# A change to a kernel

A Trainium2 kernel in raw Bass. Each change is traced through the code before it is run; then its result is given, and at the end why.

## The inputs

From the reference program:

~~~python
D_MODEL = 1024
BATCH = 1
SEQ = 512
DEPTH = 2
N_EVEN = (DEPTH + 1) // 2
N_ODD = DEPTH // 2
ALPHA = (2 * DEPTH) ** 0.25
BETA = (8 * DEPTH) ** -0.25
LN_EPS = 1e-5
MLSTM_HEADS = 4
RET_HEADS = 4
HEAD_DIM = D_MODEL // 8
MLSTM_W = MLSTM_HEADS * HEAD_DIM
RET_W = RET_HEADS * HEAD_DIM
CHUNK = 128
CONV_WIDTH = 4
IN0_SPLITS = (MLSTM_W, 2 * MLSTM_W, 3 * MLSTM_W, 4 * MLSTM_W,
              4 * MLSTM_W + MLSTM_HEADS, 4 * MLSTM_W + 2 * MLSTM_HEADS,
              4 * MLSTM_W + 2 * MLSTM_HEADS + RET_W,
              4 * MLSTM_W + 2 * MLSTM_HEADS + 2 * RET_W,
              4 * MLSTM_W + 2 * MLSTM_HEADS + 3 * RET_W)
IN0_COLS = 4 * MLSTM_W + 2 * MLSTM_HEADS + 4 * RET_W
DIL_HEADS = 8
DIL_DH = D_MODEL // 16
DIL_W = DIL_HEADS * DIL_DH
DIL_CONFIGS = ((128, 1), (512, 4), (2048, 16))
IN1_COLS = len(DIL_CONFIGS) * 3 * DIL_W
N_EXPERTS = 32
N_GROUPS = 4
EXPERTS_PER_GROUP = N_EXPERTS // N_GROUPS
TOP_K = 2
D_EXPERT = D_MODEL // 4
MOE_BLOCK = 128
def setup_inputs(seed: int = 0) -> dict:
    key = jax.random.key(seed)
    ks = jax.random.split(key, 18)
    f32 = jnp.float32
    def nrm(k, shape, scale):
        return jax.random.normal(k, shape, f32) * scale
    return {
        "x": nrm(ks[0], (BATCH, SEQ, D_MODEL), 1.0),
        "w_in_even": nrm(ks[1], (N_EVEN, D_MODEL, IN0_COLS), D_MODEL ** -0.5),
        "i_bias": nrm(ks[2], (N_EVEN, MLSTM_HEADS), 0.1),
        "f_bias": jnp.linspace(3.0, 6.0, MLSTM_HEADS)[None] + nrm(ks[3], (N_EVEN, MLSTM_HEADS), 0.1),
        "conv_w": nrm(ks[4], (N_EVEN, CONV_WIDTH, 2 * MLSTM_W), CONV_WIDTH ** -0.5),
        "conv_b": nrm(ks[5], (N_EVEN, 2 * MLSTM_W), 0.02),
        "mlstm_norm_g": 1.0 + nrm(ks[6], (N_EVEN, MLSTM_W), 0.02),
        "ret_norm_g": 1.0 + nrm(ks[7], (N_EVEN, RET_W), 0.02),
        "w_out_even": nrm(ks[8], (N_EVEN, MLSTM_W + RET_W, D_MODEL), (MLSTM_W + RET_W) ** -0.5 * BETA),
        "w_in_odd": nrm(ks[9], (N_ODD, D_MODEL, IN1_COLS), D_MODEL ** -0.5),
        "w_out_odd": nrm(ks[10], (N_ODD, DIL_W, D_MODEL), DIL_W ** -0.5 * BETA),
        "router_w": nrm(ks[11], (D_MODEL, N_EXPERTS), D_MODEL ** -0.5),
        "router_bias": nrm(ks[12], (N_EXPERTS,), 0.01),
        "w_gate": nrm(ks[13], (DEPTH, N_EXPERTS, D_MODEL, D_EXPERT), D_MODEL ** -0.5),
        "w_up": nrm(ks[14], (DEPTH, N_EXPERTS, D_MODEL, D_EXPERT), D_MODEL ** -0.5),
        "w_down": nrm(ks[15], (DEPTH, N_EXPERTS, D_EXPERT, D_MODEL), D_EXPERT ** -0.5 * BETA),
        "ln_g": 1.0 + nrm(ks[16], (DEPTH, 2, D_MODEL), 0.02),
        "ln_b": nrm(ks[17], (DEPTH, 2, D_MODEL), 0.02),
    }
def setup_inputs(seed=0):
    import zlib
    import numpy as np
    out = dict(_drawn_inputs(seed))
    spreads = {}
    factors = {'i_bias': 200.0, 'conv_b': 3.12, 'ret_norm_g': 3.468}
    for name, (base, spread) in spreads.items():
        noise = np.random.default_rng([zlib.crc32(name.encode()), seed]).standard_normal(out[name].shape)
        drawn = base * np.exp(spread * noise) if base else spread * noise
        out[name] = __import__('jax').numpy.asarray(drawn.astype(out[name].dtype))
    for name, factor in factors.items():
        out[name] = (out[name] * factor).astype(out[name].dtype)
    return out
~~~

## The kernel

This version passes the check below. Parts that the changes do not touch are left out, as marked.

~~~python
import concourse.bass as bass
from concourse import mybir
from contextlib import ExitStack, contextmanager
class Count:
    def __init__(self, eng, name="count"):
        self.eng, self.reg = eng, eng.alloc_register(name)
    def wait(self, sem, value, met):
        self.eng.reg_mov(self.reg, value)
        value = self.eng.snap(self.reg)
        self.eng.wait_ge(met, 1)
        self.eng.wait_ge(sem, value)
class Order:
    def __init__(self, eng, sem, count=None):
        self.eng, self.sem, self.n, self.loop = eng, sem, 0, None
        self.count = count or Count(eng)
    def __call__(self, ins, plain=False):
# ... lines 17 to 30 left out
def trunk(nc, x, w_in_even, i_bias, f_bias, conv_w, conv_b, mlstm_norm_g, ret_norm_g, w_out_even,
# ... lines 32 to 36 left out
    P = 128
    T, D = x.shape[1], x.shape[2]
    NT, KT = T // P, D // P
    HD = D // 8
    NH = 4
    VW = HD + 1
    DH = D // 16
    E, EG = w_gate.shape[1], 8
# ... lines 45 to 53 left out
    BIG = 1e30
# ... lines 55 to 62 left out
    with ctx:
        KB = 1024
        BASE = 20 * KB
# ... lines 66 to 68 left out
            def take(self, name, shape, dt):
                n = 1
                for s in shape[1:]:
                    n *= s
                n *= 2 if dt == bf16 else 4
                t = nc.alloc_sbuf_tensor_at(name, shape, dt, offset=self.at)
                self.at += (n + 31) // 32 * 32
                assert self.at <= self.end, name
                return t
        low = Zone(BASE - 4 * KB, KB)
        dst_hi = low.take("dst_hi", [P, 2, NT], f32)
# ... lines 80 to 86 stand in the diff
        mask = const.take("mask", [P, P], f32)
        near0 = const.take("near0", [P, 256], f32)
        before = const.take("before", [P, P], bf16)
        ones_bf = const.take("ones_bf", [P, P], bf16)
        rw = const.take("rw", [P, KT, E], f32)
        rb = const.take("rb", [P, E], f32)
        row128 = const.take("row128", [P, P], f32)
        thr = const.take("thr", [P, 8], f32)
# ... lines 95 to 101 left out
        rwg1 = Zone(const.at + KB, KB).take("rwg1", [P, KT, E], f32)
        sel4 = const.take("sel4", [4, NH, P], f32)
        cwr = Zone(const.at, 4 * KB).take("cwr", [5, D], f32)
        lngb_z = Zone(const.at, 8 * KB)
        aoh = lngb_z.take("aoh", [P, 8, P], bf16)
# ... lines 107 to 116 left out
        rstd = low.take("rstd", [P, 16], f32)
        nmr = low.take("nmr", [P, 16], f32)
        nwt = low.take("nwt", [P, 16], f32)
# ... lines 120 to 127 left out
        xt_hi = z.take("xt_hi", [P, KT, T], f32r)
        xt_lo = z.take("xt_lo", [P, KT, T], f32r)
# ... lines 130 to 143 left out
        wif_hi = pads.take("wif_hi", [P, KT, P], f32r)
        wif_lo = pads.take("wif_lo", [P, KT, P], f32r)
# ... lines 146 to 174 left out
        for i, at in enumerate((34, 82, 130)):
            z = Zone(BASE + at * KB, 48 * KB)
            wgu.append(z.take(f"wgu{i}", [P, 2, 2, KT, F], f32))
# ... lines 178 to 180 left out
        A = BASE + 178 * KB
        ht = Zone(A, 16 * KB).take("ht", [P, KT, T], f32)
        z = Zone(A, 16 * KB)
        xg = [z.take(f"xg{i}", [P, D], f32) for i in range(3)]
        xgt = z.take("xgt", [P, KT, P], f32)
# ... lines 186 to 189 left out
        sel = z.take("sel", [P, NT, E], f32)
        msel = z.take("msel", [P, NT, E], f32)
        m8g = z.take("m8g", [P, NT, 4, 8], f32)
        t1 = z.take("t1", [P, 2, NT, E], f32)
        cm = z.take("cm", [P, E, 8], f32)
        pos = z.take("pos", [P, NT, E], f32)
        far_pos = z.take("far_pos", [P, NT, E], f32)
        nb = z.take("nb", [P, E], f32)
# ... lines 198 to 203 stand in the diff
        gif = z.take("gif", [P, NT], f32)
        pen = z.take("pen", [P, NT, 4], f32)
        v8 = z.take("v8", [P, NT, 8], f32)
        i8 = z.take("i8", [P, NT, 8], u32)
        ef = z.take("ef", [P, 2, NT], f32)
        oh = z.take("oh", [P, 2, NT, E], f32)
        ohs = z.take("ohs", [P, NT, E], bf16)
        z = Zone(A + 24 * KB, 2 * KB)
        ga = z.take("ga", [P, 2, NT], f32)
        gd = z.take("gd", [P, NT], f32)
        ber = z.take("ber", [1, NOVER], f32)
        be = z.take("be", [1, 2 * TRIP + NOVER], i32)
        nif = z.take("nif", [1, 2], f32)
        ni = z.take("ni", [1, 1], i32)
# ... lines 218 to 224 stand in the diff
        sidx = [z.take(f"sidx{i}", [P, 1], i32) for i in range(2)]
        gidx = [z.take(f"gidx{i}", [P, 1], i32) for i in range(3)]
        z = Zone(20480 - 3 * KB, 3 * KB)
        sg = z.take("sg", [P, F], f32)
        hh = z.take("hh", [P, F], f32)
        htt = z.take("htt", [P, 2, P], f32)
        z = Zone(20480 - 3 * KB, 3 * KB)
        dg = [[z.take(f"dg{i}{b}", [P, P], f32) for b in range(2)] for i in range(2)]
# ... lines 233 to 239 left out
        wif = z.take("wif", [P, KT, 8], f32)
        bank = [ctx.enter_context(nc.psum_tensor(f"bank{i}", [P, 512], f32)) for i in range(8)]
        y_rows = [nc.dram_tensor(f"y_rows{i}", [2 * T, D], f32).ap() for i in range(2)]
        h_rows = [nc.dram_tensor(f"h_rows{i}", [T, D], f32).ap() for i in range(2)]
        def sem(name):
            return ctx.enter_context(nc.semaphore(name))
# ... lines 246 to 249 left out
        tile_out, stat_ready, n_ready = (sem(s) for s in ("out_tiles_done", "ln_stats_ready", "normed_ready"))
        rt_a, rt_d = sem("router_xt_act"), sem("router_xt_dve")
# ... lines 252 to 264 left out
        bank_done = sem("even_bank_done")
        kept = [sem(f"even_bank_kept{i}") for i in range(4)]
        mb_ps, mb_sb, uc_ps, uc_sb, en_sb = (sem(s) for s in
            ("m_rows_in_psum", "m_rows_ready", "u_cols_in_psum", "u_cols_ready", "exp_neg_m_ready"))
        s_ready, d_ready, pt_ready, o_ready = (sem(s) for s in
            ("scores_ready", "decay_ready", "weights_ready", "heads_out_ready"))
        mbd_ready, o_read, y_done = (sem(s) for s in
            ("masked_m_ready", "heads_out_read", "y_done"))
# ... lines 273 to 280 stand in the diff
        wgu_in = [[sem(f"gate_up_in{l}{i}") for i in range(3)] for l in range(2)]
        wd_in = [[sem(f"down_in{l}{i}") for i in range(3)] for l in range(2)]
        y_out = [[sem(f"rows_scattered{l}{i}") for i in range(2)] for l in range(2)]
        (xg_tr, xgt_a, xgt_d, gu_done, sg_ready, hh_ready, ht_tr, ht_sb, dn_done, ya_ready,
         yd_ready, idx_ready, moe_done) = (
            [sem(f"{s}{l}") for l in range(2)] for s in
            ("rows_turned", "xgt_ready_act", "xgt_ready_dve", "gate_up_done", "silu_ready",
             "hidden_ready", "hidden_transposed", "hidden_t_ready", "down_done", "y_ready_act",
# ... lines 289 to 323 left out
        def _(sp):
# ... lines 325 to 329 left out
            def load_ln(n):
# ... lines 331 to 334 left out
                for i, w in enumerate((ln_g, ln_b)):
                    sp.dma_start(lngb[:, i, :], w[n // 2, n % 2:n % 2 + 1, :].to_broadcast([P, D]))\
# ... lines 337 to 420 left out
        def _(pool):
# ... lines 422 to 426 left out
            link(pool.memset(ident[:, :], 0.0))
            pool.affine_select(out=ident[:, :], in_=ident[:, :], compare_op=ALU.not_equal, fill=1.0,
# ... lines 429 to 436 left out
            pool.memset(sel4[:, :, :], 0.0)
# ... lines 438 to 445 left out
            pool.iota(row128[:, :], pattern=[[1, P]], base=0, channel_multiplier=0, **exact)
# ... lines 447 to 449 left out
            pool.affine_select(out=mask[:, :], in_=mask[:, :], compare_op=ALU.is_ge, fill=BIG,
# ... lines 451 to 453 left out
            pool.affine_select(out=sel4[:, :, :], in_=sel4[:, :, :], compare_op=ALU.not_equal, fill=1.0,
                               base=0, pattern=[[-1, NH], [0, P]], channel_multiplier=1)
            pool.affine_select(out=dist[:, :], in_=dist[:, :], compare_op=ALU.is_ge, fill=BIG,
# ... lines 457 to 462 left out
            pool.dma_start(rw[:, :, :], router_w.rearrange("(p k) e -> p k e", p=P)).then_inc(rw_in, 16)
            for l in range(2):
                for i, w in enumerate((ln_g, ln_b)):
                    pool.dma_start(lnt[:, l, i, :], w[l, 0:1, :].rearrange("a (p k) -> p (a k)", p=P)).then_inc(lnt_in, 16)
            pool.dma_start(rb[:, :], router_bias.rearrange("(a e) -> a e", a=1).to_broadcast([P, E]))\
                .then_inc(rw_in, 16)
            pool.dma_start(gn[:, 0, :], mlstm_norm_g.to_broadcast([P, NH * HD])).then_inc(gn_in, 16)
            pool.dma_start(gn[:, 1, :], ret_norm_g.to_broadcast([P, NH * HD])).then_inc(gn_in, 16)
            for n in range(NH):
# ... lines 472 to 476 left out
                pool.tensor_tensor(mbd[:, :, :], mb[:, n, :].rearrange("p (j t) -> p j t", t=P),
                                   mask[:, None, :].to_broadcast([P, NT, P]), ALU.add).then_inc(mbd_ready, 1)
            def dispatch(l):
                def scatter(par, at):
                    pool.indirect_dma_start(
                        out=y_rows[l], out_offset=bass.IndirectOffsetOnAxis(ap=at, axis=0),
                        in_=yt[par][:, :], in_offset=None,
                        bounds_check=2 * T - 1, oob_is_err=False).then_inc(y_out[l][par], 16)
                def gather(s, at):
                    pool.indirect_dma_start(
                        out=xg[s][:, :], out_offset=None, in_=h_rows[l],
                        in_offset=bass.IndirectOffsetOnAxis(ap=at, axis=0),
                        bounds_check=T - 1, oob_is_err=False).then_inc(xg_in[l][s], 16)
                pool.wait_ge(aff_ready, l + 1)
                for s in range(3):
                    pool.memset(xg[s][:, :], 0.0).then_inc(xg_clear, 1)
                pool.wait_ge(xg_clear, 3 * l + 3)
                pool.wait_ge(rows_out, 16 * NT * (l + 1))
                pool.wait_ge(tb_ready, l + 1)
                for q in range(3):
                    gather(q, tok[:, q:q + 1])
                for q in range(NFIX):
                    pool.wait_ge(xg_tr[l], q + 1)
                    gather(q % 3, tok[:, q + 3:q + 4])
# ... lines 501 to 533 left out
        def _(act):
            link = Order(act, act_o)
            def split_xt(base, tiles):
                for k in tiles:
                    act.wait_ge(xt_ps, base + k + 1)
                    act.activation(xt_hi[:, k, :], bank[k][:, :], ACT.Copy).then_inc(xt_h, 1)
            def split_unit(u, slot):
                act.wait_ge(raw_in[slot], 16 * loads_of(u))
                act.wait_ge(unit_done, u + 1)
                act.activation(wh[slot][:, :, :], raw[slot][:, :, :], ACT.Copy).then_inc(w_hi, 1)
# ... lines 544 to 548 left out
            act.activation(wif_hi[:, :, 0:4], wif[:, :, 0:4], ACT.Copy)
            act.activation(wif_hi[:, :, 32:36], wif[:, :, 4:8], ACT.Copy).then_inc(gate_hi, 1)
# ... lines 551 to 555 left out
            def keep_bank(c, i):
                bank_ready(c, i)
                if c == 2:
                    ins = act.activation(og[:, 0, i, :], bank[i][:, :], ACT.Sigmoid)
                elif c == 7:
                    ins = act.activation(og[:, 1, i, :], bank[i][:, :], ACT.Silu)
                elif c in (3, 6):
                    ins = act.activation(v[:, c // 4, i, :, 0:HD], bank[i][:, :].rearrange("p (h e) -> p h e", e=HD),
                                         ACT.Copy)
                else:
                    ins = act.activation(qk[:, 1, c - 4, i, :], bank[i][:, :], ACT.Copy)
# ... lines 567 to 571 left out
            def decays(n):
# ... lines 573 to 579 left out
                for kb in range(NT):
                    u_s, left = uc[:, kb, n:n + 1], T - P * (kb + 1)
                    if left:
                        act.activation(dd[n % 2][:, OFF[kb] + P:OFF[kb] + P + left], mb[:, n, P * (kb + 1):T],
                                       ACT.Exp, scale=-1.0, bias=u_s)
                    ins = act.activation(dd[n % 2][:, OFF[kb]:OFF[kb] + P], mbd[:, kb, :],
                                         ACT.Exp, scale=-1.0, bias=u_s)
                ins.then_inc(d_ready, 1)
            def y_turned(n):
                act.wait_ge(xt_ps, KT + n + 1)
                dst = (yrt_hi if n >= NH else ymt_hi)[:, n % NH, :]
                act.activation(dst, bank[4 + n % NH][:, :], ACT.Copy).then_inc(xt_h, 1)
# ... lines 592 to 596 left out
            act.activation(ex[:, :], ex[:, :], ACT.Ln, bias=one[0:4, 0:1]).then_inc(gate_ln, 1)
            split_unit(4, 0)
            act.wait_ge(mb_ps, 1)
            for i in range(2):
                ins = act.activation(mb[:, i, :], bank[4 + i][:, :], ACT.Copy)
# ... lines 602 to 637 left out
            decays(7)
            split_unit(16, 0)
            for i in range(4):
                keep_bank(7, i)
            split_unit(17, 1)
            for n in range(NH, 2 * NH):
                y_turned(n)
            split_unit(18, 0)
# ... lines 646 to 672 stand in the diff
                    if not isinstance(q, int) or q:
                        act.wait_ge(gu_done[l], q)
                    for k in range(4):
                        ins = act.activation(xgt[:, k, :], bank[0][:, k * P:(k + 1) * P], ACT.Identity,
                                             scale=lnt[:, l, 0, k:k + 1], bias=lnt[:, l, 1, k:k + 1])
                    ins.then_inc(xgt_a[l], 1)
                def pair(q, par, first):
                    act.wait_ge(gu_done[l], q + 1)
# ... lines 681 to 687 left out
                    act.activation(htt[:, :, :], bank[4][:, 0:2 * P].rearrange("p (k t) -> p k t", t=P),
                                   ACT.Copy).then_inc(ht_sb[l], 1)
                    act.wait_ge(dn_done[l], q + 1)
                def keep_y(par):
                    act.activation(yt[par][:, 0:512], bank[5][:, :], ACT.Copy).then_inc(ya_ready[l], 1)
# ... lines 693 to 717 left out
            def keep_odd(c, i):
# ... lines 719 to 723 left out
                if o is None:
                    ins = act.activation(v3[:, 0, i, :], bank[i][:, :], ACT.Copy)
                elif g is None:
                    ins = act.activation(v3[:, 1:3, i, 256 * o:256 * (o + 1)],
                                         bank[i][:, :].rearrange("p (g c) -> p g c", g=2), ACT.Copy)
                elif g == 0:
                    ins = act.activation(kg0[:, 2 * o + i - 2, :], bank[i][:, :], ACT.Copy)
                else:
                    ins = act.activation(k12[:, 2 * o + i - 2, g - 1, :].rearrange("p (a j) -> p a j", a=4),
                                         perm(bank[i][:, :]), ACT.Copy)
                ins.then_inc(kept[i], 1)
            def exps(n):
                hp, t = divmod(n, NT)
                act.wait_ge(nm_ready, n + 1)
                for b in range(2):
                    s = sc[n % 2][b][:, (0 if t else P):T]
                    ins = act.activation(s, s, ACT.Exp, scale=SLOPES[2 * hp + b], bias=nm[:, n, b:b + 1],
                                         accum_out=dn[:, n, b:b + 1])
                ins.then_inc(p_ready, 1)
            def keep_weights(n):
# ... lines 744 to 748 left out
                act.activation(pts[hp // 3][0][:, T * t + lo:T * (t + 1)], bank[4 + 2 * (n % 2)][:, lo:T], ACT.Copy)\
                   .then_inc(pta, 1)
            def heads_hi(hp):
                act.wait_ge(o2_ready, hp + 1)
                act.activation(in_row_order(yo_hi[:, hp, :]), in_step_order(bank[3 if hp == 2 else 6][:, :]), ACT.Copy).then_inc(yh, 1)
# ... lines 754 to 792 left out
        def _(dve):
            link = Order(dve, dve_o)
            dve.sem_inc(w_lo, 2)
            def split_xt(base, tiles):
                for k in tiles:
                    dve.wait_ge(xt_h, base + k + 1)
                    dve.tensor_tensor(xt_lo[:, k, :], bank[k][:, :], xt_hi[:, k, :], ALU.subtract)\
                       .then_inc(xt_l, 1)
            def split_unit(u, slot):
                dve.wait_ge(w_hi, u + 1)
                dve.tensor_tensor(wl[slot][:, :, :], raw[slot][:, :, :], wh[slot][:, :, :], ALU.subtract)\
                   .then_inc(w_lo, 1)
            def rsqrt(var, n, at=0):
                y, w, s = rstd[:, at:at + n], nwt[:, at:at + n], nmr[:, at:at + n]
                link(dve.tensor_scalar(s, var, EPS, None, ALU.add))
                link(dve.tensor_scalar(y.bitcast(i32), s.bitcast(i32), -0.5, 1597463007.0, ALU.mult, ALU.add))
                for _ in range(3):
                    link(dve.scalar_tensor_tensor(w, y, -0.5, y, ALU.mult, ALU.mult))
                    link(dve.tensor_tensor(w, w, s, ALU.mult))
# ... lines 812 to 817 stand in the diff
                link(dve.scalar_tensor_tensor(dst_lo[:, :, :], dst_hi[:, :, :], -64.0, dst_of[:, :, :], ALU.mult, ALU.add))
            for u in range(2):
                split_xt(0, range(4 * u, 4 * u + 4))
                split_unit(u, u)
            dve.wait_ge(gate_hi, 1)
            for c, row in ((0, 0), (4, 32)):
                ins = dve.tensor_tensor(wif_lo[:, :, row:row + 4], wif[:, :, c:c + 4], wif_hi[:, :, row:row + 4],
                                        ALU.subtract)
# ... lines 826 to 836 left out
            def gate_scan():
                dve.wait_ge(gate_ln, 1)
                link(dve.scalar_tensor_tensor(zf[:, :], mrow[:, :], 0.0, ex[:, :], ALU.min, ALU.subtract))
                link(dve.memset(ex[:, :], 1.0))
                link(dve.tensor_tensor_scan(mrow[:, :], ex[:, :], zf[:, :], 0.0, ALU.mult, ALU.add))
                link(dve.tensor_tensor(rows[0:4, :], rows[0:4, :], mrow[:, :], ALU.subtract))
                link(dve.tensor_copy(zf[:, :], mrow[:, :]))
                link(dve.tensor_tensor_scan(mrow[:, :], rows[0:4, :], rows[0:4, :], 0.0, ALU.max, ALU.max))
                dve.scalar_tensor_tensor(rows[32:36, :], zf[:, :], -1.0, mrow[:, :], ALU.mult, ALU.subtract)\
# ... lines 846 to 892 left out
            def norm_mlstm(n):
# ... lines 894 to 900 left out
                for t in range(NT):
                    dve.scalar_tensor_tensor(hm[:, t, :], hm[:, t, :], mv[:, t, 0:1], gn[:, 0, n * HD:(n + 1) * HD],
                                             ALU.subtract, ALU.mult)
# ... lines 904 to 907 left out
            def centre_retention(n):
# ... lines 909 to 916 left out
                for t in range(NT):
                    ins = dve.scalar_tensor_tensor(v[:, 0, t, hd, 0:HD], head_out(n, t), mvr[:, NT * hd + t, 0:1],
                                                   gn[:, 1, hd * HD:(hd + 1) * HD], ALU.subtract, ALU.mult)
# ... lines 920 to 926 left out
            def y_turned(n):
                dve.wait_ge(xt_h, KT + n + 1)
                hi, lo = (yrt_hi, yrt_lo) if n >= NH else (ymt_hi, ymt_lo)
                dve.tensor_tensor(lo[:, n % NH, :], bank[4 + n % NH][:, :], hi[:, n % NH, :], ALU.subtract)\
# ... lines 931 to 943 left out
            dve.wait_ge(mb_ps, 1)
            for i in (2, 3):
                ins = dve.tensor_copy(mb[:, i, :], bank[4 + i][:, :])
            ins.then_inc(mb_sb, 1)
            convolve(1, 2)
            convolve(1, 3)
            split_unit(5, 1)
# ... lines 951 to 957 stand in the diff
            split_unit(6, 0)
            split_unit(7, 1)
            split_unit(8, 0)
            weigh(0)
            keep_bank(3, 2)
            keep_bank(3, 3)
            split_unit(9, 1)
# ... lines 965 to 1006 left out
            def out_norm(l):
                def add_and_count(t):
                    if t < 3:
                        dve.wait_ge(tile_out, 3 * l + t + 1)
                    else:
                        dve.wait_ge(unit_done, (U_WOUT2 if l else U_WOUT + 2) + 4)
                    for c in range(2):
                        hs = h[:, t, c * C:(c + 1) * C]
                        ins = dve.scalar_tensor_tensor(hs, hs, ALPHA, bank[4 * c + t][:, :], ALU.mult, ALU.add)
                    link(ins)
                    for s in range(2):
                        ins = tile_stats(t, s)
                    link(ins)
                    link(dve.bn_aggr(mv[:, t, :], stat[:, 2 * t:2 * t + 2, :]))
                def scale_of(at, n):
# ... lines 1022 to 1035 stand in the diff
                link(ins)
                rsqrt(mv[:, 0:NT, 1], NT)
                dve.wait_ge(ln_in, 32 * (n + 1))
                for t in range(NT):
                    link(dve.scalar_tensor_tensor(h[:, t, :], h[:, t, :], mv[:, t, 0:1], lngb[:, 0, :],
                                                  ALU.subtract, ALU.mult))
                    dve.scalar_tensor_tensor(h[:, t, :], h[:, t, :], rstd[:, t:t + 1], lngb[:, 1, :],
                                             ALU.mult, ALU.add).then_inc(ln_out[t % 2], 1)
# ... lines 1044 to 1052 stand in the diff
                link(ins)
                link(dve.tensor_tensor(gs[:, :, 0:4], m8g[:, :, :, 0], m8g[:, :, :, 1], ALU.add))
                for t in range(NT):
                    ins = dve.max(gm[:, t, :], gs[:, t, :])
                link(ins)
                for t in range(NT):
                    ins = dve.max_index(gi[:, t, :], gm[:, t, :], gs[:, t, :])
# ... lines 1060 to 1070 stand in the diff
                for t in range(NT):
                    ins = dve.max_index(i8[:, t, :], v8[:, t, :], msel[:, t, :])
                link(ins)
                link(dve.tensor_copy(ef[:, :, :], i8[:, :, 0:2].rearrange("p t c -> p c t")))
                for c in range(2):
                    ins = dve.tensor_tensor(oh[:, c, :, :], row(E)[:, None, :].to_broadcast([P, NT, E]),
                                            ef[:, c, :, None].to_broadcast([P, NT, E]), ALU.is_equal)
                link(ins)
                dve.tensor_tensor(ohs[:, :, :], oh[:, 0, :, :], oh[:, 1, :, :], ALU.add).then_inc(oh_ready, 1)
                dve.wait_ge(cnt_ps, l + 1)
                link(dve.tensor_tensor(cm[:, :, :], bank[5][:, P:P + E, None].to_broadcast([P, E, 8]),
                                       thr[:, None, :].to_broadcast([P, E, 8]), ALU.is_gt))
                link(dve.tensor_reduce(nb[:, :], cm[:, :, :], AX.X, ALU.add))
                link(dve.tensor_scalar(nb[:, :], nb[:, :], 1.0, 0.0, ALU.subtract, ALU.max))
                link(dve.tensor_tensor_scan(ov_end[:, :], one[:, 0:1].to_broadcast([P, E]), nb[:, :], 0.0,
                                            ALU.mult, ALU.add))
                link(dve.tensor_tensor(ov_at[:, :], ov_end[:, :], nb[:, :], ALU.subtract))
                link(dve.tensor_scalar(ov_at[:, :], ov_at[:, :], float(B), float(B * (E - 1)), ALU.mult, ALU.add))
                link(dve.tensor_tensor(ov_at[:, :], ov_at[:, :], e64[:, :], ALU.subtract))
                rank = bank[5][:, 0:NT * E].rearrange("p (t e) -> p t e", e=E)
                dve.tensor_tensor(pos[:, :, :], rank, e64[:, None, :].to_broadcast([P, NT, E]), ALU.add)
                link(dve.scalar_tensor_tensor(far_pos[:, :, :], rank, float(B), ov_at[:, None, :].to_broadcast([P, NT, E]),
                                              ALU.is_ge, ALU.mult))
                link(dve.tensor_tensor(pos[:, :, :], pos[:, :, :], far_pos[:, :, :], ALU.add))
                for c in range(2):
                    ins = dve.tensor_tensor(t1[:, c, :, :], oh[:, c, :, :], pos[:, :, :], ALU.mult)
                link(ins)
                link(dve.tensor_reduce(dest[:, :], t1[:, :, :, :].rearrange("p c t e -> p (c t) e"), AX.X, ALU.add))
                link(dve.tensor_copy(di[:, :], dest[:, :]))
# ... lines 1100 to 1106 stand in the diff
                for n, val in enumerate((dst_hi, dst_lo)):
                    ins = dve.tensor_tensor(bv[:, :, n * NCOL:(n + 1) * NCOL], eq[:, :, :],
                                            val[:, :, :].rearrange("p c t -> p (c t)")[:, :, None]
                                            .to_broadcast([P, 8, NCOL]), ALU.mult)
                ins.then_inc(ab_ready, 1)
                dve.wait_ge(tb_ps, l + 1)
# ... lines 1113 to 1118 stand in the diff
                link(dve.tensor_reduce(ga[:, :, :], t1[:, :, :, :], AX.X, ALU.add))
                link(dve.tensor_tensor(gd[:, :], ga[:, 0, :], ga[:, 1, :], ALU.add))
                link(dve.reciprocal(gd[:, :], gd[:, :]))
                link(dve.tensor_tensor(ga[:, :, :], ga[:, :, :], gd[:, None, :].to_broadcast([P, 2, NT]), ALU.mult))
                link(dve.tensor_tensor(cmp[0:1, :, :], ov_end[0:1, None, :].to_broadcast([1, NOVER, E]),
                                       row(NOVER)[0:1, :, None].to_broadcast([1, NOVER, E]), ALU.is_le))
                link(dve.tensor_reduce(ber[0:1, :], cmp[0:1, :, :], AX.X, ALU.add))
                dve.tensor_scalar(be[0:1, 2 * TRIP:], ber[0:1, :], float(E - 1), None, ALU.min)
                dve.tensor_copy(be[0:1, 0:2 * TRIP], row128[0:1, 2 * NFIX:2 * NFIX + 2 * TRIP])
# ... lines 1128 to 1130 left out
            def experts(l):
                def keep_rows(q):
# ... lines 1133 to 1135 left out
                    for k in range(4, 8):
                        ins = dve.tensor_scalar(xgt[:, k, :], bank[1][:, (k - 4) * P:(k - 3) * P], lnt[:, l, 0, k:k + 1],
                                                lnt[:, l, 1, k:k + 1], ALU.mult, ALU.add)
# ... lines 1139 to 1196 left out
            def distances():
# ... lines 1198 to 1200 left out
                link(dve.tensor_scalar(near_t[:, 0:256], near0[:, :], 0.0, -BIG, ALU.is_gt, ALU.mult))
                link(dve.scalar_tensor_tensor(near0[:, P:256], near0[:, P:256], 0.0, near_t[:, P:256], ALU.add, ALU.add))
                link(dve.tensor_scalar(near_t[:, 0:P], near0[:, 0:P], -float(P), -BIG, ALU.is_lt, ALU.mult))
                link(dve.tensor_tensor(near0[:, 0:P], near0[:, 0:P], near_t[:, 0:P], ALU.add))
                link(dve.tensor_scalar(near1[:, :, :], near1[:, :, :], acol[:, 1:2], None, ALU.add))
                link(dve.tensor_scalar(far_, near1[:, :, :], 0.0, -BIG, ALU.is_gt, ALU.mult))
# ... lines 1207 to 1211 left out
                link(dve.scalar_tensor_tensor(near1[:, 1, :], rest[:, :], -BIG, near1[:, 1, :], ALU.mult, ALU.add))
# ... lines 1213 to 1245 left out
            def diagonals(n):
                dve.wait_ge(p_ready, n + 1)
                link(dve.reciprocal(rd[:, n, :], dn[:, n, :]))
                for b in range(2):
                    ins = dve.tensor_scalar(dg[n % 2][b][:, :], ident[:, :], rd[:, n, b:b + 1], None, ALU.mult)
# ... lines 1251 to 1258 left out
            def heads_lo(hp):
                dve.wait_ge(yh, hp + 1)
                dve.tensor_tensor(in_row_order(yo_lo[:, hp, :]), in_step_order(bank[3 if hp == 2 else 6][:, :]),
                                  in_row_order(yo_hi[:, hp, :]), ALU.subtract).then_inc(yl, 1)
# ... lines 1263 to 1318 left out
        def _(pe):
            pe.sem_inc(unit_done, 2)
            def keep_warm(n, b=7):
                for _ in range(n):
                    pe.matmul(bank[b][:, :], ident[:, :], dist[:, :], start=True, stop=True)
            def transpose_tiles(nk, src):
                for k in range(nk):
                    for t in range(NT):
                        ins = pe.transpose(bank[k][:, t * P:(t + 1) * P], src(k, t), ident[:, :])
# ... lines 1328 to 1333 left out
            for t in range(NT):
                pe.wait_ge(x_in[t], 16)
                for k in range(KT):
                    ins = pe.transpose(bank[k][:, t * P:(t + 1) * P], h[:, t, k * P:(k + 1) * P], ident[:, :])
                    if t == NT - 1:
                        ins.then_inc(xt_ps, 1)
            def taps():
                pe.wait_ge(cw_in, 32)
                pe.wait_ge(xt_l, KT)
                for k in range(8):
                    ins = pe.transpose(bank[6][:, 5 * k:5 * k + 5], cwr[0:5, k * P:(k + 1) * P], ident[0:5, 0:5])
                ins.then_inc(cw_ps, 1)
            def gates():
                pe.wait_ge(gate_lo, 1)
                for k in range(KT):
                    for n, (xp, wp) in enumerate(((xt_hi, wif_hi), (xt_hi, wif_lo), (xt_lo, wif_hi))):
                        ins = pe.matmul(bank[7][:, :], wp[:, k, :], xp[:, k, :], start=(k == 0 and n == 0),
                                        stop=(k == KT - 1 and n == 2))
                ins.then_inc(gate_tr, 1)
            def m_rows():
                pe.wait_ge(rows_ready, 1)
                for i in range(NH):
                    ins = pe.matmul(bank[4 + i][:, :], sel4[0:4, i, :], mrow[0:4, :], start=True, stop=True)
                ins.then_inc(mb_ps, 1)
            def u_cols():
                pe.wait_ge(mb_sb, 2)
                for t in range(NT):
                    ins = pe.transpose(bank[4][:, 64 * t:64 * t + 64], rows[:, t * P:(t + 1) * P], ident[0:64, 0:64])
                ins.then_inc(uc_ps, 1)
# ... lines 1363 to 1372 stand in the diff
                if tiles[0] == 0:
                    pe.wait_ge(w_lo, u + 3)
                    if c == 0:
                        pe.wait_ge(xt_l, 4 * (half + 1))
                for i in tiles:
                    if half == 0 and c:
                        pe.wait_ge(kept[i], c)
# ... lines 1380 to 1391 left out
            def out_part(c, tiles):
                if tiles[0] == 0:
                    pe.wait_ge(w_lo, U_WOUT + c + 3)
                    pe.wait_ge(xt_l, KT + NH)
                for i in tiles:
                    if c == 0:
                        pe.wait_ge(kept[i], 8)
                    else:
                        pe.wait_ge(xt_l, KT + NH + i + 1)
# ... lines 1401 to 1410 left out
                                        start=(first and kk == 0 and n == 0), stop=(kk == 3 and n == 2))
                if t == 3:
                    ins.then_inc(unit_done, 1)
                elif c:
                    ins.then_inc(tile_out, 1)
            def turn_normed(l, t):
                pe.wait_ge(n_ready, NT * l + t + 1)
# ... lines 1418 to 1431 stand in the diff
                pe.wait_ge(w_lo, u + 3)
                tile(0, 0)
                tile(1, 0)
                pe.wait_ge(w_lo, u + 4)
                tile(0, 1)
                tile(1, 1)
                tile(2, 0)
                tile(2, 1)
                tile(3, 0)
                tile(3, 1)
# ... lines 1442 to 1453 stand in the diff
                    pe.wait_ge(silu_done, 5 + n)
                    if n:
                        pe.wait_ge(o_read, n)
                else:
                    pe.wait_ge(kept[hd], 6)
                if n == NH:
                    pe.wait_ge(xt_l, KT + NH)
# ... lines 1461 to 1481 left out
            def y_turn(n):
                pe.wait_ge(y_done, n + 1)
                pe.wait_ge(pt_ready, 2 * NH if n >= NH else NH)
                for t in range(NT):
                    ins = pe.transpose(bank[4 + n % NH][:, t * P:(t + 1) * P],
                                       og[:, n // NH, t, (n % NH) * HD:(n % NH + 1) * HD], ident[:, :])
# ... lines 1488 to 1535 left out
            pe.wait_ge(xt_l, KT + 2 * NH)
            out_and_logits(0, yrt_hi, yrt_lo, U_WOUT + 2, False)
            def router(l):
                keep_warm(4)
# ... lines 1540 to 1543 left out
                                        ohs[:, s, :], start=(s == 0), stop=(s == t))
                for s in range(NT):
                    ins = pe.matmul(bank[5][:, P:P + E], ones_bf[:, :], ohs[:, s, :],
                                    start=(s == 0), stop=(s == NT - 1))
                ins.then_inc(cnt_ps, 1)
            def experts(l):
                pe.wait_ge(ab_ready, l + 1)
                for c in range(8):
# ... lines 1552 to 1558 stand in the diff
                        pe.wait_ge(xgt_d[l], q)
                    for k in range(KT):
                        ins = pe.transpose(bank[k // 4][:, (k % 4) * P:(k % 4 + 1) * P], xg[s][:, k:D:KT],
                                           ident[:, :])
                    ins.then_inc(xg_tr[l], 1)
                def gate_up(q, s, first):
                    pe.wait_ge(xgt_a[l], q + 1)
                    pe.wait_ge(xgt_d[l], q + 1)
                    if not first:
                        pe.wait_ge(hh_ready[l], q)
                    for k in range(KT):
                        for b in range(2):
                            ins = pe.matmul(bank[2][B * b:B * (b + 1), :], xgt[:, k, B * b:B * (b + 1)],
                                            wgu[s][:, b, :, k, :], start=(k == 0), stop=(k == KT - 1))
                    ins.then_inc(gu_done[l], 1)
                def hidden_t(q, first):
# ... lines 1575 to 1577 left out
                    for k in range(2):
                        ins = pe.transpose(bank[4][:, k * P:(k + 1) * P], hh[:, k:F:2], ident[:, :])
# ... lines 1580 to 1623 left out
            keep_warm(0)
            transpose_tiles(KT, lambda k, t: h[:, t, k * P:(k + 1) * P])
            def odd_part(v, tiles):
                c, half, slot = v // 2, v % 2, v % 2
                g, o = ODD[c]
                if tiles[0] == 0:
                    pe.wait_ge(w_lo, U_ODD + v + 3)
                    if c == 0:
                        pe.wait_ge(xt_l, 2 * KT + 4 * (half + 1))
# ... lines 1633 to 1791 left out
~~~

## The check

Each version is built for the chip and then run in the instruction-level simulator with its race detector on. The run must end, and the outputs must be finite and agree with the reference within bounds. A version can fail by a data race, a semaphore race, a deadlock, NaN or inf, wrong values, a read of memory that it has not written, or a refusal by the build. The simulator fills memory that was never written with NaN and refuses most reads of bytes that still belong to an earlier tile.

## Change 1, to the kernel above

~~~diff
--- before.py
+++ after.py
@@ -80,7 +80,8 @@
         dst_lo = low.take("dst_lo", [P, 2, NT], f32)
         dst_i = low.take("dst_i", [P, 2, NT], i32)
         lnt = low.take("lnt", [P, 2, 2, KT], f32)
-        bw = low.take("bw", [1, 2, E], f32)
+        bwc = low.take("bwc", [P, 2], f32)
+        row_bf = low.take("row_bf", [P, P], bf16)
         const = Zone(BASE, 18 * KB)
         ident = const.take("ident", [P, P], f32)
         dist = const.take("dist", [P, T], f32)
@@ -198,6 +199,7 @@
         ov_end = z.take("ov_end", [P, E], f32)
         ov_at = z.take("ov_at", [P, E], f32)
         aff = z.take("aff", [P, NT, E], f32)
+        afft = z.take("afft", [P, P], f32)
         gs = z.take("gs", [P, NT, 8], f32)
         gm = z.take("gm", [P, NT, 8], f32)
         gi = z.take("gi", [P, NT, 8], u32)
@@ -218,7 +220,7 @@
         dest = z.take("dest", [P, 8], f32)
         di = z.take("di", [P, 8], i32)
         pf = z.take("pf", [P, 8], f32)
-        rm = z.take("rm", [P, 8], f32)
+        rm = z.take("rm", [P, 8], bf16)
         td = z.take("td", [P, NCOL], i32)
         tok = z.take("tok", [P, NCOL], i32)
         tdf = z.take("tdf", [P, NCOL], f32)
@@ -273,8 +275,9 @@
         ln_out = [sem("ln_out_even_tiles"), sem("ln_out_odd_tiles")]
         rows_out, xg_clear = sem("h_rows_stored"), sem("xg_cleared")
         xg_in = [[sem(f"rows_gathered{l}{i}") for i in range(3)] for l in range(2)]
-        rt_ps, lg_ps, aff_ready = (sem(s) for s in
-            ("router_xt_in_psum", "logits_in_psum", "affinities_ready"))
+        rt_ps, lg_ps, afft_ready, aff_ps, aff_ready = (sem(s) for s in
+            ("router_xt_in_psum", "logits_in_psum", "turned_affinities_ready", "affinities_in_psum",
+             "affinities_ready"))
         oh_ready, cnt_ps, blk_ready, ab_ready, tb_ps, tb_ready = (sem(s) for s in
             ("onehots_ready", "counts_in_psum", "blocks_ready", "table_terms_ready",
              "tables_in_psum", "tables_ready"))
@@ -646,27 +649,27 @@
             split_unit(19, 1)
             def router(l):
                 def normalise(t):
-                    act.wait_ge(stat_ready, 3 * l + (1 if t < 2 else t))
+                    act.wait_ge(stat_ready, 2 * l + (1 if t < 3 else 2))
                     act.activation(h[:, t, :], h[:, t, :], ACT.Identity, scale=rstd[:, t:t + 1],
                                    bias=nmr[:, 8 + t:9 + t]).then_inc(n_ready, 1)
                     act.wait_ge(n_ready, NT * l + t + 1)
                     act.dma_start(h_rows[l][t * P:(t + 1) * P, :], h[:, t, :]).then_inc(rows_out, 16)
                 def keep_turned(t):
                     act.wait_ge(rt_ps, NT * l + t + 1)
-                    for c in range(2 if t < 3 else 1):
-                        ins = act.activation(ht[:, 4 * c:4 * c + 4, t * P:(t + 1) * P],
-                                             bank[t + 4 * c][:, :].rearrange("p (k t) -> p k t", t=P), ACT.Copy)
-                    ins.then_inc(rt_a, 1)
+                    act.activation(ht[:, 0:4, t * P:(t + 1) * P], bank[t][:, :].rearrange("p (k t) -> p k t", t=P),
+                                   ACT.Copy).then_inc(rt_a, 1)
                 act.activation(warm[:, :], one[0:1, 0:1], ACT.Sigmoid)
                 for t in range(3):
                     normalise(t)
-                for t in range(3):
+                keep_turned(0)
+                normalise(3)
+                for t in range(1, NT):
                     keep_turned(t)
-                normalise(3)
-                keep_turned(3)
                 act.wait_ge(lg_ps, l + 1)
-                act.activation(aff[:, :, :], bank[0][:, 0:NT * E].rearrange("p (t e) -> p t e", e=E),
-                               ACT.Sigmoid).then_inc(aff_ready, 1)
+                act.activation(afft[:, :], bank[0][:, 0:P], ACT.Sigmoid, bias=bwc[:, l:l + 1]).then_inc(afft_ready, 1)
+                act.wait_ge(aff_ps, l + 1)
+                act.activation(aff[:, :, :], bank[1][:, 0:P].rearrange("p (t e) -> p t e", e=E), ACT.Copy)\
+                   .then_inc(aff_ready, 1)
             def experts(l):
                 def keep_rows(q):
                     act.wait_ge(xg_tr[l], q + 1)
@@ -812,6 +815,7 @@
                     link(dve.scalar_tensor_tensor(y, w, 1.5, y, ALU.add, ALU.mult))
             def slot_terms():
                 dve.wait_ge(consts, 1)
+                dve.tensor_copy(row_bf[:, :], row128[:, :])
                 link(dve.tensor_copy(dst_i[:, :, :], dst_of[:, :, :]))
                 link(dve.tensor_scalar(dst_i[:, :, :], dst_i[:, :, :], 6, None, ALU.arith_shift_right))
                 link(dve.tensor_copy(dst_hi[:, :, :], dst_i[:, :, :]))
@@ -951,7 +955,8 @@
             dve.wait_ge(uc_ps, 1)
             dve.tensor_copy(uc[:, :, :], bank[4][:, 0:256].rearrange("p (t c) -> p t c", c=64)).then_inc(uc_sb, 1)
             dve.wait_ge(bw_ps, 1)
-            dve.tensor_copy(bw[:, :, :].rearrange("p l e -> p (l e)"), bank[5][0:1, 0:2 * E])
+            for t in range(NT):
+                dve.tensor_copy(bwc[E * t:E * (t + 1), :], bank[5][0:E, 0:2])
             link(dve.tensor_tensor(rwg1[:, :, :], rw[:, :, :], lnt[:, 1, 0, :, None].to_broadcast([P, KT, E]), ALU.mult))
             dve.tensor_tensor(rw[:, :, :], rw[:, :, :], lnt[:, 0, 0, :, None].to_broadcast([P, KT, E]), ALU.mult)\
                .then_inc(rwg_ready, 1)
@@ -1022,14 +1027,15 @@
                     rsqrt(mv[:, at:at + n, 1], n, at)
                     dve.scalar_tensor_tensor(nmr[:, 8 + at:8 + at + n], mv[:, at:at + n, 0], -1.0, rstd[:, at:at + n],
                                              ALU.mult, ALU.mult).then_inc(stat_ready, 1)
-                add_and_count(0)
-                add_and_count(1)
-                scale_of(0, 2)
-                for t in (2, 3):
+                for t in range(3):
                     add_and_count(t)
-                    scale_of(t, 1)
-                dve.wait_ge(rt_ps, NT * l + 4)
-                dve.tensor_copy(ht[:, 4:8, 3 * P:4 * P], bank[7][:, :].rearrange("p (k t) -> p k t", t=P)).then_inc(rt_d, 1)
+                scale_of(0, 3)
+                add_and_count(3)
+                scale_of(3, 1)
+                for t in range(NT):
+                    dve.wait_ge(rt_ps, NT * l + t + 1)
+                    dve.tensor_copy(ht[:, 4:8, t * P:(t + 1) * P], bank[4 + t][:, :].rearrange("p (k t) -> p k t", t=P))\
+                       .then_inc(rt_d, 1)
             def layer_norm(n):
                 for t in range(NT):
                     ins = dve.bn_aggr(mv[:, t, :], stat[:, 2 * t:2 * t + 2, :])
@@ -1044,9 +1050,9 @@
             def route(l):
                 row = lambda n: row128[:, 0:n]
                 link(dve.memset(gs[:, :, :], -BIG))
-                dve.wait_ge(aff_ready, l + 1)
                 dve.wait_ge(rw_in, 32)
-                link(dve.tensor_tensor(sel[:, :, :], aff[:, :, :], rb[:, None, :].to_broadcast([P, NT, E]), ALU.add))
+                dve.wait_ge(aff_ps, l + 1)
+                link(dve.tensor_tensor(sel[:, :, :], bank[1][:, 0:P].rearrange("p (t e) -> p t e", e=E), rb[:, None, :].to_broadcast([P, NT, E]), ALU.add))
                 for t in range(NT):
                     for g in range(E // EG):
                         ins = dve.max(m8g[:, t, g, :], sel[:, t, EG * g:EG * (g + 1)])
@@ -1060,11 +1066,11 @@
                 link(ins)
                 link(dve.tensor_copy(gif[:, :], gi[:, :, 0]))
                 link(dve.tensor_tensor(pen[:, :, :], row(4)[:, None, :].to_broadcast([P, NT, 4]),
-                                       gif[:, :, None].to_broadcast([P, NT, 4]), ALU.is_equal))
-                link(dve.tensor_scalar(pen[:, :, :], pen[:, :, :], 1.0, BIG, ALU.subtract, ALU.mult))
-                link(dve.tensor_tensor(msel[:, :, :].rearrange("p t (g e) -> p t g e", e=EG),
-                                       sel[:, :, :].rearrange("p t (g e) -> p t g e", e=EG),
-                                       pen[:, :, :, None].to_broadcast([P, NT, 4, EG]), ALU.add))
+                                       gif[:, :, None].to_broadcast([P, NT, 4]), ALU.not_equal))
+                link(dve.scalar_tensor_tensor(msel[:, :, :].rearrange("p t (g e) -> p t g e", e=EG),
+                                              pen[:, :, :, None].to_broadcast([P, NT, 4, EG]), -BIG,
+                                              sel[:, :, :].rearrange("p t (g e) -> p t g e", e=EG),
+                                              ALU.mult, ALU.add))
                 for t in range(NT):
                     ins = dve.max(v8[:, t, :], msel[:, t, :])
                 link(ins)
@@ -1100,7 +1106,7 @@
                 link(dve.tensor_scalar(di[:, :], di[:, :], 7, None, ALU.arith_shift_right))
                 link(dve.tensor_copy(pf[:, :], di[:, :]))
                 link(dve.scalar_tensor_tensor(rm[:, :], pf[:, :], -float(P), dest[:, :], ALU.mult, ALU.add))
-                link(dve.tensor_tensor(aoh[:, :, :], row(P)[:, None, :].to_broadcast([P, 8, P]),
+                link(dve.tensor_tensor(aoh[:, :, :], row_bf[:, None, :].to_broadcast([P, 8, P]),
                                        rm[:, :, None].to_broadcast([P, 8, P]), ALU.is_equal))
                 link(dve.tensor_tensor(eq[:, :, :], row(NCOL)[:, None, :].to_broadcast([P, 8, NCOL]),
                                        pf[:, :, None].to_broadcast([P, 8, NCOL]), ALU.is_equal))
@@ -1113,6 +1119,7 @@
                 link(dve.tensor_scalar(tdf[:, :], bank[6][:, 0:NCOL], 64.0, float(EMPTY), ALU.mult, ALU.add))
                 link(dve.tensor_tensor(td[:, :], bank[6][:, NCOL:2 * NCOL], tdf[:, :], ALU.add))
                 dve.tensor_scalar(tok[:, :], td[:, :], 1, None, ALU.arith_shift_right).then_inc(tb_ready, 1)
+                dve.wait_ge(aff_ready, l + 1)
                 for c in range(2):
                     ins = dve.tensor_tensor(t1[:, c, :, :], oh[:, c, :, :], aff[:, :, :], ALU.mult)
                 link(ins)
@@ -1363,10 +1370,8 @@
             def bias_logits():
                 pe.wait_ge(rw_in, 32)
                 pe.wait_ge(lnt_in, 4 * 16)
-                for l in range(2):
-                    for k in range(KT):
-                        ins = pe.matmul(bank[5][0:1, l * E:(l + 1) * E], lnt[:, l, 1, k:k + 1], rw[:, k, :],
-                                        start=(k == 0), stop=(k == KT - 1))
+                for k in range(KT):
+                    ins = pe.matmul(bank[5][0:E, 0:2], rw[:, k, :], lnt[:, :, 1, k], start=(k == 0), stop=(k == KT - 1))
                 ins.then_inc(bw_ps, 1)
             def even_part(u, tiles):
                 c, half, slot = u // 2, u % 2, u % 2
@@ -1418,14 +1423,16 @@
                 for k in range(KT):
                     ins = pe.transpose(bank[t + k // 4 * 4][:, k % 4 * P:(k % 4 + 1) * P], h[:, t, k:D:KT], ident[:, :])
                 ins.then_inc(rt_ps, 1)
-            def logits(l, t):
-                pe.wait_ge(rt_a, NT * l + t + 1)
-                if t == 3:
-                    pe.wait_ge(rt_d, l + 1)
+            def logits(l):
+                pe.wait_ge(rt_a, NT * (l + 1))
+                pe.wait_ge(rt_d, NT * (l + 1))
                 for k in range(KT):
-                    pe.matmul(bank[0][:, t * E:(t + 1) * E], ht[:, k, t * P:(t + 1) * P], (rwg1 if l else rw)[:, k, :],
-                              start=(k == 0), stop=False)
-                return pe.matmul(bank[0][:, t * E:(t + 1) * E], sel4[0:1, 0, :], bw[0:1, l, :], start=False, stop=True)
+                    for t in range(NT):
+                        ins = pe.matmul(bank[0][E * t:E * (t + 1), 0:P], (rwg1 if l else rw)[:, k, :],
+                                        ht[:, k, t * P:(t + 1) * P], start=(k == 0), stop=(k == KT - 1))
+                ins.then_inc(lg_ps, 1)
+                pe.wait_ge(afft_ready, l + 1)
+                pe.transpose(bank[1][:, 0:P], afft[:, :], ident[:, :]).then_inc(aff_ps, 1)
             def out_and_logits(l, hi, lo, u, first):
                 def tile(t, c):
                     out_tile(hi, lo, t, c, first)
@@ -1442,12 +1449,9 @@
                 normed_logits(l)
             def normed_logits(l):
                 pe.wait_ge(rwg_ready, 1)
-                for t in range(3):
+                for t in range(NT):
                     turn_normed(l, t)
-                for t in range(3):
-                    logits(l, t)
-                turn_normed(l, 3)
-                logits(l, 3).then_inc(lg_ps, 1)
+                logits(l)
             def scores(n):
                 j, hd = n // NH, n % NH
                 if n < NH:
@@ -1552,7 +1556,6 @@
                     ins = pe.matmul(bank[6][:, 0:2 * NCOL], aoh[:, c, :], bv[:, c, :],
                                     start=(c == 0), stop=(c == 7))
                 ins.then_inc(tb_ps, 1)
-                keep_warm(5)
                 def turn(q, s):
                     if not isinstance(q, int) or q:
                         pe.wait_ge(xgt_a[l], q)
~~~

### Trace

1. Hunks in order.
- `low`: `bw` (256 B) leaves; `bwc` [P,2] (32 B padded) and `row_bf` [P,P] bf16 (256 B) enter.
- Routing zone: `afft` [P,P] f32, 512 B. `rm` becomes bf16.
- Semaphores: `afft_ready` and `aff_ps` are new.
- ACT router: `stat_ready` thresholds go to two per layer; `keep_turned` takes only banks 0..3; the sigmoid goes into `afft`; a Copy goes from bank 1 to `aff`.
- DVE: `row_bf` copy; four `bwc` copies from bank 5; stats grouped 3+1; four `ht` copies from banks 4..7; `sel` from bank 1; penalty rewritten; `aoh` from `row_bf`; `aff_ready` wait moved.
- PE: `bias_logits` turned; `logits` turned into 32-row output tiles in bank 0; transpose into bank 1; `normed_logits` flattened; `keep_warm(5)` gone.

2. Space. `low` grows by 32 B. Its printed takes are now 96+128+32+256+192 = 704 of 1024 bytes; the takes on lines 120 to 127 are left out, so the total cannot be formed. Routing zone from `sel` to `ohs`: 512·3 + 1024·2 + 512·2 + 128·3 + 512 (`aff`) + 512 (`afft`) + 128·3 + 32 + 64 + 128·2 + 32 + 1024 + 256 = 8064 bytes. The zone's creation is left out; the next zone starts at `A + 24 * KB`, and `ht` fills `A` to `A + 16 * KB`. If the zone begins at `A + 16 * KB`, 8064 fits in 8192.

3. `bias_logits`. Stationary `rw[:, k, :]` is [128,32] and moving `lnt[:, :, 1, k]` is [128,2] with a 16-element step, so the output [32,2] fits `bank[5][0:E, 0:2]`. One group, start at k=0 and stop at k=7. DVE waits `bw_ps`, then copies to partitions 0, 32, 64 and 96; each copy spans 32 partitions, and the input comes from PSUM. `rw` is scaled in place only after that wait. ACT's later read of `bwc` follows `lg_ps`, which follows `rt_d`, incremented by DVE long after these copies and the intervening links. Ordered.

4. Are the statistics counts consistent? `scale_of(0, 3)` gives 2l+1 and `scale_of(3, 1)` gives 2l+2. For l=0, ACT waits 1,1,1 and then 2; for l=1, 3,3,3 and then 4. `scale_of(0, 3)` touches columns 0..2 and 8..10; the second call touches 3 and 11. No overlap with ACT's reads of the first three tiles.

5. Can the new order deadlock? PE finishes all out tiles, including `tile(3, 1)`, before `normed_logits`. ACT normalises 0..2, then `keep_turned(0)` needs `rt_ps` at 4l+1, which PE gives after `n_ready` 4l+1. ACT then needs stats for tile 3; DVE reaches them without waiting on `rt_ps`. DVE's four copies come after `scale_of(3, 1)`. PE's fourth turn needs `n_ready` 4l+4 and gets it from `normalise(3)`. The chain ends.

6. Logits. ACT increments `rt_a` four times per layer and DVE `rt_d` four times; PE waits 4 then 8 on both. All reads of banks 0..7 are thus done before bank 0 is written. For k=0, t=0..3 start groups on partitions 0..31, 32..63, 64..95 and 96..127. Each group has its own quadrant, and the PSUM page of the Trainium skill makes the zero region bank × quadrant, so interleaving by k is safe. Middle k=4 accumulates; k=7 stops, and `lg_ps` rises after t=3. Column tiles in one bank are permitted.

7. Transposed sigmoid. Row 32t+e of `afft` is expert e for tile t, and `bwc` repeats the bias at each 32t. The transpose gives token rows and column 32t+e, matching `"p (t e) -> p t e"`. PE waits `afft_ready`, and bank 1's old reader is covered by `rt_a`. Values and ordering of this write hold.

8. Who reads bank 1 after `aff_ps`? ACT: `act.wait_ge(aff_ps, l + 1)`, then `act.activation(aff[:, :, :], bank[1][:, 0:P]...)`. DVE: `dve.wait_ge(aff_ps, l + 1)`, then `tensor_tensor(sel[:, :, :], bank[1][:, 0:P]...)`. At l=0 the single increment to 1 frees both; at l=1 the increment to 2 does. Does another line separate them? DVE's earlier `rw_in` wait was met long before, and the `gs` memset runs ahead of the PE work. The `aff_ready` wait, which would order DVE behind ACT, now stands after the `tok` write. ACT waits on nothing from DVE after `aff_ps`. Both engines stream 128 columns of all four quadrants of one bank from the same release. The Trainium skill's PSUM page says ACT and VectorE reads on one bank × quadrant collide too, and return mostly wrong data. No printed line closes this.

9. Other DVE changes. `pen` is 1 for unchosen groups; times -1e30 plus `sel` masks them, and 0 leaves `sel` intact. `rm` and `row_bf` hold integers 0..127, exact in bf16. `row_bf` copies `row128` after `consts` ≥ 1; the increment of `consts` is left out, so whether it covers the iota is not visible. `aff` is read for `t1` only after the moved `aff_ready` wait.

10. Reuse afterwards. Pool clears `xg`, which overlays `ht`, after `aff_ready`; that follows `lg_ps`, so the matmul reads of `ht` are over. Expert turns write bank 1 only after gathered rows, which need `aff_ready` and `tb_ready`, so both reads of bank 1 precede them. Removing `keep_warm(5)` removes no semaphore.

11. Weighing. The arithmetic, counts and reuse hold in the printed lines. What remains is step 8: two engines released together onto one PSUM bank and the same quadrants. Both accesses are reads, so a detector that looks only for a write in the pair would let it through, and that is the main route to a pass. If bank conflicts between readers count, it is met in layer 0's routing, before any output. The forecast is a PSUM bank conflict on bank 1.

Verdict before the run: it fails with a data race (chance of passing: 42 in 100).

### Result

The version failed with a data race.

~~~text
PsumBankConflict: PSUM bank conflict (core 0): Activation READ(bank1) and the earlier DVE READ(bank1) both use PSUM bank 1, partitions 0-31, and nothing orders them: the earlier instruction is DVE instruction #404 and engine Activation is only synchronized with DVE instructions through #402.
Prior Instruction I-3966 : DVE TensorTensor wait:S[affinities_in_psum]>=1 out=[dt.float32@sel_156_set:[[128, 128], [1, 128]]] in=[dt.float32@bank1_set:[[512, 128], [1, 128]], dt.float32@rb_62_set:[[32, 128], [0, 4], [1, 32]]] op=AluOpType.add  update:S[dve_order]++1
Current Instruction I-2449 : ACT Activation wait:S[affinities_in_psum]>=1 out=[dt.float32@aff_166_set:[[128, 128], [1, 128]]] in=[dt.float32@bank1_set:[[512, 128], [1, 128]], 0, 1, 0] func=ActivationFunctionType.Copy  update:S[affinities_ready]++1
~~~

## Trying a fix

Step 8 found this: the message's earlier DVE READ #404 is its `sel` add and the Activation READ its `aff` copy, ACT being synchronized only through #402. A repair can order the pair; `oh_ready`, which DVE raises after the linked `sel` add, keeps DVE's early start.

~~~diff
--- before.py
+++ after.py
@@ -669,4 +669,5 @@
                 act.activation(afft[:, :], bank[0][:, 0:P], ACT.Sigmoid, bias=bwc[:, l:l + 1]).then_inc(afft_ready, 1)
                 act.wait_ge(aff_ps, l + 1)
+                act.wait_ge(oh_ready, l + 1)
                 act.activation(aff[:, :, :], bank[1][:, 0:P].rearrange("p (t e) -> p t e", e=E), ACT.Copy)\
                    .then_inc(aff_ready, 1)
~~~

DVE raises `oh_ready` once per layer, after its bank 1 read, and needs `aff_ready` only after `tok`, so the new wait closes no cycle. The later `aff_ready` still precedes Pool's clears and gathers, so bank 1 should be reused only after both reads. No space is added. The remaining risk is a fault that the conflict hid, in the bias copies, table terms or left-out lines; a pass is more likely. Chance of passing: 80 in 100.

The patched version passed the check.

The patched version passed, though it was not run on a chip. The patch cures the fault: ACT's bank 1 read now follows DVE's. It gives up the overlap of the `aff` copy with the expert selection, since `oh_ready` rises after `ohs`, later than the `sel` add alone requires. That `link` makes DVE wait for the `sel` add before it goes on to `ohs` rests on left-out lines of `Order`; the message shows the add raising `dve_order`, and the pass agrees with it. The rest of change 1 stays. No other place needs mending in the printed lines.

## Why change 1 failed

The deciding rule is on the Trainium skill's PSUM page: two engines may not access one bank × 32-partition quadrant at once, reads included. Before the change only Activation read the logits bank there; `sel` came from `aff` in SBUF after `dve.wait_ge(aff_ready, l + 1)`.

That page measured Activation and Vector read pairs on trn2 raising `PSUM_COLLISION` and mostly returning wrong data, so on a chip the results can be wrong when the reads overlap. This kernel was not run on one.

The trace in hindsight. Step 8 holds and decided the case. The run settles the doubt in step 11: the detector does count two reads as a conflict. Recounted sums agree: 704 bytes in `low`, 8064 in the routing zone, and stat waits 1,1,1,2 and 3,3,3,4. Step 2 rested on a guessed zone start, and step 9 left the coverage of `consts` open; the patched version keeps the `afft` and `row_bf` takes and the `row_bf` copy and passes.

To carry over. When a change makes a second engine read a PSUM bank directly and moves its old wait later, list every other engine that may access the same quadrants of that bank in the meantime, whether the same semaphore releases it or another. Two reads of one bank and quadrant by Activation and Vector need an order between them just as a write does.
